# MoE routing in the layer-1 output projection: router logits taken from the rows before layer norm, with the norm's gain folded into the router weights and its bias, mean and scale folded in afterwards

A Trainium2 kernel in Tile, reviewed for correctness before it was run.

## The reference

~~~python
import jax
import jax.numpy as jnp
from jax import lax
import numpy as np
D_MODEL = 1024
BATCH = 1
SEQ = 512
DEPTH = 2
HEAD_DIM = 64
N_HEADS = 8
N_KV = 2
HPG = N_HEADS // N_KV
ATTN_W = N_HEADS * HEAD_DIM
KV_W = N_KV * HEAD_DIM
CONV_CH = D_MODEL - ATTN_W
CONV_W = 3
D_MIX = ATTN_W + CONV_CH
CMP_BLOCK = 32
CMP_STRIDE = 16
CMP_HIDDEN = 256
SEL_BLOCK = 64
SEL_TOPN = 16
WINDOW = 512
WIN_QBLOCK = 128
SEL_QCHUNK = 64
D_FF = 2816
N_EXPERTS = 8
TOP_K = 2
D_FF_EXPERT = 1408
N_DENSE = (DEPTH + 1) // 2
N_MOE = DEPTH // 2
ALPHA = (2 * DEPTH) ** 0.25
BETA = (8 * DEPTH) ** -0.25
LN_EPS = 1e-5
NEG = -1e30
FORCE = 1e9
SPLIT_WIDTHS = (ATTN_W, KV_W, KV_W, KV_W, KV_W, KV_W, KV_W, 3 * N_HEADS, CONV_CH, CONV_CH, CONV_CH)
D_IN = sum(SPLIT_WIDTHS)
kernel_name = 'hymba_nsa_shortconv_deepnorm_moe'
def layer_norm(x, g, b):
    xf = x.astype(jnp.float32)
    mu = jnp.mean(xf, -1, keepdims=True)
    var = jnp.mean(jnp.square(xf - mu), -1, keepdims=True)
    return ((xf - mu) * lax.rsqrt(var + LN_EPS) * g + b).astype(x.dtype)
def compress(k, pos, w1, b1, w2, b2):
    bsz, g, s, dh = k.shape
    ratio = CMP_BLOCK // CMP_STRIDE
    n_cmp = s // CMP_STRIDE - ratio + 1
    blocks = k.reshape(bsz, g, s // CMP_STRIDE, CMP_STRIDE, dh)
    win = jnp.concatenate([blocks[:, :, r:r + n_cmp] for r in range(ratio)], axis=3)
    win = (win + pos).reshape(bsz, g, n_cmp, CMP_BLOCK * dh)
    return jax.nn.gelu(win @ w1 + b1) @ w2 + b2
def cmp_attention(q, kc, vc):
    s_len = q.shape[3]
    n = kc.shape[2]
    t = jnp.arange(s_len)
    ends = jnp.arange(n) * CMP_STRIDE + CMP_BLOCK - 1
    mask = ends[None, :] <= t[:, None]
    sc = jnp.einsum('bghsd,bgnd->bghsn', q, kc).astype(jnp.float32) * HEAD_DIM ** -0.5
    p = jax.nn.softmax(jnp.where(mask, sc, NEG), axis=-1) * mask
    o = jnp.einsum('bghsn,bgnd->bghsd', p.astype(vc.dtype), vc)
    return o, p
def select_blocks(p_cmp, s_len):
    n = p_cmp.shape[-1]
    n_sel = s_len // SEL_BLOCK
    cs = jnp.arange(n) * CMP_STRIDE
    ss = jnp.arange(n_sel) * SEL_BLOCK
    overlap = ((cs[:, None] < ss[None, :] + SEL_BLOCK) & (cs[:, None] + CMP_BLOCK > ss[None, :])).astype(jnp.float32)
    imp = jnp.einsum('bghsn,nj->bgsj', p_cmp, overlap)
    t = jnp.arange(s_len)[:, None]
    j = jnp.arange(n_sel)[None, :]
    cur = t // SEL_BLOCK
    valid = j * SEL_BLOCK <= t
    forced = (j == 0) | (j == cur) | (j == cur - 1)
    score = jnp.where(forced, FORCE, jnp.where(valid, imp, NEG))
    _, idx = lax.top_k(score, min(SEL_TOPN, n_sel))
    return idx
def sel_attention(q, ks, vs, idx):
    bsz, g, hpg, s_len, dh = q.shape
    n_sel = s_len // SEL_BLOCK
    k_top = idx.shape[-1]
    nc = s_len // SEL_QCHUNK
    kb = ks.reshape(bsz, g, n_sel, SEL_BLOCK, dh)
    vb = vs.reshape(bsz, g, n_sel, SEL_BLOCK, dh)
    qc = q.reshape(bsz, g, hpg, nc, SEL_QCHUNK, dh).transpose(3, 0, 1, 2, 4, 5)
    ic = idx.reshape(bsz, g, nc, SEL_QCHUNK, k_top).transpose(2, 0, 1, 3, 4)
    starts = jnp.arange(nc) * SEL_QCHUNK
    gather = jax.vmap(jax.vmap(lambda blk, ix: blk[ix]))
    def chunk(args):
        qq, ii, start = args
        kg = gather(kb, ii)
        vg = gather(vb, ii)
        sc = jnp.einsum('bghqd,bgqkrd->bghqkr', qq, kg).astype(jnp.float32) * HEAD_DIM ** -0.5
        pos = ii[..., None] * SEL_BLOCK + jnp.arange(SEL_BLOCK)
        tq = start + jnp.arange(SEL_QCHUNK)
        mask = (pos <= tq[None, None, :, None, None])[:, :, None]
        sc = jnp.where(mask, sc, NEG).reshape(bsz, g, hpg, SEL_QCHUNK, k_top * SEL_BLOCK)
        p = jax.nn.softmax(sc, axis=-1).reshape(bsz, g, hpg, SEL_QCHUNK, k_top, SEL_BLOCK)
        return jnp.einsum('bghqkr,bgqkrd->bghqd', p.astype(vg.dtype), vg)
    o = lax.map(chunk, (qc, ic, starts))
    return o.transpose(1, 2, 3, 0, 4, 5).reshape(bsz, g, hpg, s_len, dh)
def win_attention(q, kw, vw):
    bsz, g, hpg, s_len, dh = q.shape
    nb = s_len // WIN_QBLOCK
    span = WINDOW // WIN_QBLOCK
    ksz = (span + 1) * WIN_QBLOCK
    padw = ((0, 0), (0, 0), (WINDOW, 0), (0, 0))
    kp = jnp.pad(kw, padw).reshape(bsz, g, nb + span, WIN_QBLOCK, dh)
    vp = jnp.pad(vw, padw).reshape(bsz, g, nb + span, WIN_QBLOCK, dh)
    kband = jnp.concatenate([kp[:, :, i:i + nb] for i in range(span + 1)], axis=3)
    vband = jnp.concatenate([vp[:, :, i:i + nb] for i in range(span + 1)], axis=3)
    qb = q.reshape(bsz, g, hpg, nb, WIN_QBLOCK, dh)
    sc = jnp.einsum('bghnqd,bgnkd->bghnqk', qb, kband).astype(jnp.float32) * HEAD_DIM ** -0.5
    blk = jnp.arange(nb)[:, None, None] * WIN_QBLOCK
    tq = blk + jnp.arange(WIN_QBLOCK)[None, :, None]
    sk = blk - WINDOW + jnp.arange(ksz)[None, None, :]
    mask = (sk <= tq) & (tq - sk < WINDOW) & (sk >= 0)
    p = jax.nn.softmax(jnp.where(mask, sc, NEG), axis=-1)
    o = jnp.einsum('bghnqk,bgnkd->bghnqd', p.astype(vband.dtype), vband)
    return o.reshape(bsz, g, hpg, s_len, dh)
def short_conv(u, b_gate, c_gate, w):
    s_len = u.shape[1]
    z = jnp.pad(c_gate * u, ((0, 0), (CONV_W - 1, 0), (0, 0)))
    y = z[:, 0:s_len] * w[0]
    for i in range(1, CONV_W):
        y = y + z[:, i:i + s_len] * w[i]
    return b_gate * y
def hybrid_mixer(h, w_in, cmp_pos, cmp_w1, cmp_b1, cmp_w2, cmp_b2, conv_w, w_o):
    bsz, s_len, _ = h.shape
    z = h @ w_in
    offsets = np.cumsum(SPLIT_WIDTHS)[:-1].tolist()
    q, kc, vc, ks, vs, kw, vw, gates, u, bg, cg = jnp.split(z, offsets, axis=-1)
    q = q.reshape(bsz, s_len, N_KV, HPG, HEAD_DIM).transpose(0, 2, 3, 1, 4)
    def kv(t):
        return t.reshape(bsz, s_len, N_KV, HEAD_DIM).transpose(0, 2, 1, 3)
    kc_c = compress(kv(kc), cmp_pos[0], cmp_w1[0], cmp_b1[0], cmp_w2[0], cmp_b2[0])
    vc_c = compress(kv(vc), cmp_pos[1], cmp_w1[1], cmp_b1[1], cmp_w2[1], cmp_b2[1])
    o_cmp, p_cmp = cmp_attention(q, kc_c, vc_c)
    idx = select_blocks(p_cmp, s_len)
    o_sel = sel_attention(q, kv(ks), kv(vs), idx)
    o_win = win_attention(q, kv(kw), kv(vw))
    g = jax.nn.sigmoid(gates).reshape(bsz, s_len, 3, N_KV, HPG).transpose(2, 0, 3, 4, 1)[..., None]
    o_attn = g[0] * o_cmp + g[1] * o_sel + g[2] * o_win
    o_attn = o_attn.transpose(0, 3, 1, 2, 4).reshape(bsz, s_len, ATTN_W)
    o_conv = short_conv(u, bg, cg, conv_w)
    return jnp.concatenate([o_attn, o_conv], axis=-1) @ w_o
def swiglu(h, wg, wu, wd):
    return (jax.nn.silu(h @ wg) * (h @ wu)) @ wd
def moe_swiglu(h, w_router, wg, wu, wd):
    logits = (h @ w_router).astype(jnp.float32)
    top_v, top_i = lax.top_k(logits, TOP_K)
    w_top = jax.nn.softmax(top_v, axis=-1)
    gate = jnp.sum(jax.nn.one_hot(top_i, N_EXPERTS, dtype=jnp.float32) * w_top[..., None], axis=-2)
    out = jnp.zeros_like(h)
    for e in range(N_EXPERTS):
        out = out + gate[..., e:e + 1].astype(h.dtype) * swiglu(h, wg[e], wu[e], wd[e])
    return out
def setup_inputs(seed: int = 0) -> dict:
    key = jax.random.key(seed)
    ks = jax.random.split(key, 24)
    def nrm(k, shape, scale):
        return jax.random.normal(k, shape, jnp.float32) * scale
    return {
        'x': nrm(ks[0], (BATCH, SEQ, D_MODEL), 1.0),
        'ln_in_g': 1.0 + nrm(ks[1], (D_MODEL,), 0.02),
        'ln_in_b': nrm(ks[2], (D_MODEL,), 0.02),
        'w_in': nrm(ks[3], (DEPTH, D_MODEL, D_IN), D_MODEL ** -0.5),
        'cmp_pos': nrm(ks[4], (DEPTH, 2, CMP_BLOCK, HEAD_DIM), 0.1),
        'cmp_w1': nrm(ks[5], (DEPTH, 2, CMP_BLOCK * HEAD_DIM, CMP_HIDDEN), (CMP_BLOCK * HEAD_DIM) ** -0.5),
        'cmp_b1': nrm(ks[6], (DEPTH, 2, CMP_HIDDEN), 0.02),
        'cmp_w2': nrm(ks[7], (DEPTH, 2, CMP_HIDDEN, HEAD_DIM), CMP_HIDDEN ** -0.5),
        'cmp_b2': nrm(ks[8], (DEPTH, 2, HEAD_DIM), 0.02),
        'conv_w': nrm(ks[9], (DEPTH, CONV_W, CONV_CH), CONV_W ** -0.5),
        'w_o': nrm(ks[10], (DEPTH, D_MIX, D_MODEL), BETA * D_MIX ** -0.5),
        'ln1_g': 1.0 + nrm(ks[11], (DEPTH, D_MODEL), 0.02),
        'ln1_b': nrm(ks[12], (DEPTH, D_MODEL), 0.02),
        'ln2_g': 1.0 + nrm(ks[13], (DEPTH, D_MODEL), 0.02),
        'ln2_b': nrm(ks[14], (DEPTH, D_MODEL), 0.02),
        'ffn_wg': nrm(ks[15], (N_DENSE, D_MODEL, D_FF), D_MODEL ** -0.5),
        'ffn_wu': nrm(ks[16], (N_DENSE, D_MODEL, D_FF), D_MODEL ** -0.5),
        'ffn_wd': nrm(ks[17], (N_DENSE, D_FF, D_MODEL), BETA * D_FF ** -0.5),
        'moe_router': nrm(ks[18], (N_MOE, D_MODEL, N_EXPERTS), D_MODEL ** -0.5),
        'moe_wg': nrm(ks[19], (N_MOE, N_EXPERTS, D_MODEL, D_FF_EXPERT), D_MODEL ** -0.5),
        'moe_wu': nrm(ks[20], (N_MOE, N_EXPERTS, D_MODEL, D_FF_EXPERT), D_MODEL ** -0.5),
        'moe_wd': nrm(ks[21], (N_MOE, N_EXPERTS, D_FF_EXPERT, D_MODEL), BETA * D_FF_EXPERT ** -0.5),
    }
def reference(x, ln_in_g, ln_in_b, w_in, cmp_pos, cmp_w1, cmp_b1, cmp_w2, cmp_b2, conv_w, w_o,
              ln1_g, ln1_b, ln2_g, ln2_b, ffn_wg, ffn_wu, ffn_wd,
              moe_router, moe_wg, moe_wu, moe_wd):
    h = layer_norm(x, ln_in_g, ln_in_b)
    for l in range(DEPTH):
        m = hybrid_mixer(h, w_in[l], cmp_pos[l], cmp_w1[l], cmp_b1[l], cmp_w2[l], cmp_b2[l],
                         conv_w[l], w_o[l])
        h = layer_norm(ALPHA * h + m, ln1_g[l], ln1_b[l])
        if l % 2 == 0:
            f = swiglu(h, ffn_wg[l // 2], ffn_wu[l // 2], ffn_wd[l // 2])
        else:
            f = moe_swiglu(h, moe_router[l // 2], moe_wg[l // 2], moe_wu[l // 2], moe_wd[l // 2])
        h = layer_norm(ALPHA * h + f, ln2_g[l], ln2_b[l])
    return h
_drawn_inputs = setup_inputs
def setup_inputs(seed=0):
    import zlib
    import numpy as np
    out = dict(_drawn_inputs(seed))
    spreads = {}
    factors = {'cmp_pos': 3.635, 'cmp_b1': 21.726, 'cmp_b2': 7.286}
    for name, (base, spread) in spreads.items():
        noise = np.random.default_rng([zlib.crc32(name.encode()), seed]).standard_normal(out[name].shape)
        drawn = base * np.exp(spread * noise) if base else spread * noise
        out[name] = jnp.asarray(drawn.astype(out[name].dtype))
    for name, factor in factors.items():
        out[name] = (out[name] * factor).astype(out[name].dtype)
    return out
~~~

## The kernel before

This version passed the check below.

Parts that the change does not touch are left out, as marked.

~~~python
from contextlib import ExitStack
import concourse.bass as bass
import concourse.tile as tile
from concourse import mybir
from concourse._compat import with_exitstack
F32 = mybir.dt.float32
F32R = mybir.dt.float32r
BF = mybir.dt.bfloat16
F16 = mybir.dt.float16
I32 = mybir.dt.int32
AF = mybir.ActivationFunctionType
OP = mybir.AluOpType
AX = mybir.AxisListType
PSUM = bass.MemoryType.PSUM
S, D, NT, KD = 512, 1024, 4, 8
DEPTH = 2
ALPHA = (2 * DEPTH) ** 0.25
EPS = 1e-5
NEG = -1e30
D_FF, NF = 2816, 22
NE, FE, NFE = 8, 1408, 11
NC = 31
CAPS = (160, 168, 152, 144, 136, 132, 128, 128)
TURN = (0, 5, 1, 4, 2, 3, 6, 7)
CAP, CH = 168, 80
# ... lines 26 to 33 left out
BANKS = {"mm": 2, "tr": 2, "s": 3, "po": 1}
XS, WS, HS, GS = 2.0 ** 6, 2.0 ** 8, 2.0 ** 5, 2.0 ** 12
C_KC, C_VC, C_KS, C_VS, C_KW, C_VW, C_G, C_U, C_B, C_C = 512, 640, 768, 896, 1024, 1152, 1280, 1304, 1816, 2328
class Trunk:
    def __init__(self, ctx, tc, t, out):
        self.ctx, self.tc, self.nc, self.t, self.out = ctx, tc, tc.nc, t, out
        self.st = {}
    def pool(self, name, bufs=1, space=None, ctx=None):
        kw = {} if space is None else {"space": space}
        return (ctx or self.ctx).enter_context(self.tc.tile_pool(name=name, bufs=bufs, reuse_waits="tile", **kw))
    def setup(self):
# ... lines 45 to 50 left out
        self.h = self.state.tile([128, NT, D], F32, name="h")
        self.gb = self.ring.tile([128, 2, D], F32, name="stage", bufs=3)
# ... lines 53 to 57 left out
        self.eps = c.tile([128, 1], F32, name="eps")
        nc.vector.memset(self.eps, EPS)
        early = self.state.tile([128, 2, 128], I32, name="xl")
        jp, jc = early[:, 0], early[:, 1].rearrange("p (t n) -> p t n", t=NT)
        nc.gpsimd.iota(jp, pattern=[[1, 128]], base=0, channel_multiplier=-1)
        self.ident = c.tile([128, 128], F32, name="ident")
        nc.vector.tensor_scalar(self.ident, jp, 0.0, None, op0=OP.is_equal)
        self.identb = c.tile([128, 128], BF, name="identb")
        nc.vector.tensor_copy(self.identb, self.ident)
        self.cneg = c.tile([128, 128], BF, name="cneg")
        nc.vector.tensor_scalar(self.cneg, jp, 0.0, NEG, op0=OP.is_gt, op1=OP.mult)
        self.fold = c.tile([128, 64], F32, name="fold")
        nc.vector.tensor_tensor(self.fold, self.ident[:, 0:64], self.ident[:, 64:128], op=OP.add)
        nc.gpsimd.iota(jc, pattern=[[-128, NT], [16, 32]], base=31, channel_multiplier=-1)
        self.nneg = c.tile([128, NT, 32], BF, name="nneg")
        nc.vector.tensor_scalar(self.nneg, jc, 0.0, NEG, op0=OP.is_gt, op1=OP.mult)
        self.nkeep = c.tile([128, NT, 32], BF, name="nkeep")
        nc.vector.tensor_scalar(self.nkeep, jc, 0.0, None, op0=OP.is_le)
        self.nkeep8 = c.tile([128, 8, 8], BF, name="nkeep8")
# ... lines 77 to 79 left out
        self.before = c.tile([128, 128], BF, name="before")
        nc.vector.tensor_scalar(self.before, jp, 0.0, None, op0=OP.is_gt)
        self.ones = c.tile([128, 128], BF, name="ones")
        nc.vector.memset(self.ones, 1.0)
        self.slots = c.tile([128, CAP], F16, name="slots")
        nc.gpsimd.iota(self.slots, pattern=[[1, CAP]], base=1, channel_multiplier=0, allow_small_or_imprecise_dtypes=True)
        self.toks = c.tile([128, NT], F16, name="toks")
        nc.gpsimd.iota(self.toks, pattern=[[128, NT]], base=0, channel_multiplier=1, allow_small_or_imprecise_dtypes=True)
        self.dump = c.tile([128, 2], F32, name="dump")
        nc.gpsimd.iota(self.dump, pattern=[[CH, 2]], base=S, channel_multiplier=1, allow_small_or_imprecise_dtypes=True)
    def columns_load(self, ip):
        nc, t = self.nc, self.t
        rows = ip.tile([128, 128], F32, name="rows")
# ... lines 93 to 99 left out
    def columns(self, rows):
        nc = self.nc
        p = self.psum()
        nc.tensor.transpose(p[:, 0:128], rows, self.ident)
        self.cols = self.const.tile([128, 100], F32, name="cols")
        nc.vector.tensor_copy(self.cols, p[:, 0:100])
    def psum(self, tag="mm"):
        return self.ps.tile([128, 512], F32, name=tag, bufs=BANKS[tag])
    def block(self, shape, pieces):
        st = self.ring.tile(list(shape), F32, name="stage", bufs=3)
        for dst, src in pieces(st):
            self.nc.sync.dma_start(dst, src)
        return st
    def split(self, st, n, groups=1, pool=None, bufs=4, eng=None):
        nc = self.nc
        hi, lo = ((pool or self.ring).tile([128, 1024], F32R, name=x, bufs=bufs) for x in ("whi", "wlo"))
        pat = "p (k n) -> p k n" if groups == 1 else "p (k g n) -> p k g n"
        kw = {"n": n} if groups == 1 else {"n": n // groups, "g": groups}
        h, o = (x.rearrange(pat, **kw) for x in (hi, lo))
        nc.scalar.activation(h, st, AF.Copy)
        (eng or nc.vector).tensor_tensor(o, st, h.bitcast(F32), op=OP.subtract)
        return (x.rearrange("p (k n) -> p k n", n=n) for x in (hi, lo))
    def ln_params(self, g, b):
        gb = self.ring.tile([128, 2, D], F32, name="stage", bufs=3)
        self.ln_load(gb, g, b)
        return gb
    def ln_load(self, gb, g, b):
        for i, v in enumerate((g, b)):
            self.nc.sync.dma_start(gb[:, i], bass.AP(tensor=v.tensor, offset=v.offset, ap=[[0, 128], [1, D]]))
    def ln_stats(self, tt, half):
        if half == 0:
            self.st[tt] = self.small.tile([128, 2, 6], F32, name="st")
        self.nc.vector.bn_stats(self.st[tt][:, half], self.h[:, tt, half * 512:(half + 1) * 512])
    def ln_rows(self, x, st, gb):
        nc = self.nc
        m = x.shape[0]
        mv, rs = (self.small.tile([128, n], F32, name=name)[0:m] for name, n in (("mv", 2), ("rs", 1)))
        nc.vector.bn_aggr(mv, st)
        nc.scalar.activation(rs, mv[:, 1:2], AF.Sqrt, bias=self.eps[0:m])
        nc.vector.reciprocal(rs, rs)
        self.rows_scaled(x, mv[:, 0:1], rs, gb)
        return mv
    def ln_norm(self, tt, gb):
        return self.ln_rows(self.h[:, tt], self.st[tt], gb)
    def split_t(self, tt):
        nc = self.nc
        if tt == 0:
            self.xh, self.xl = (self.state.tile([128, KD, S], F32R, name=n) for n in ("xh", "xl"))
        for half in range(2):
            p = self.psum("tr")
            for k in range(4):
                kk = half * 4 + k
                nc.tensor.transpose(p[:, k * 128:(k + 1) * 128], self.h[:, tt, kk * 128:(kk + 1) * 128], self.ident)
            v = p.rearrange("p (k q) -> p k q", k=4)
            hi = self.xh[:, half * 4:half * 4 + 4, tt * 128:(tt + 1) * 128]
            lo = self.xl[:, half * 4:half * 4 + 4, tt * 128:(tt + 1) * 128]
            nc.scalar.activation(hi, v, AF.Copy)
            nc.vector.tensor_tensor(lo, v, hi.bitcast(F32), op=OP.subtract)
    def mm3(self, p, pairs, k0, k1, first=True, last=True, shared=False):
        n = 0
        total = 3 * (k1 - k0)
        for k in range(k0, k1):
            wh, wl, xh, xl = pairs(k)
            for a, b in ((wh, xh), (wh, xl), (wl, xh)):
                self.nc.tensor.matmul(p, a, b, start=first and n == 0, stop=last and n == total - 1,
                                      skip_group_check=shared)
                n += 1
    def proj_t(self, st, groups=1):
        hi, lo = self.split(st, 128, groups)
        p = self.psum()
        self.mm3(p, lambda k: (hi[:, k], lo[:, k], self.xh[:, k], self.xl[:, k]), 0, KD)
        return p
    def proj_first(self, sts, engs=(None,) * 4):
        ws = [tuple(self.split(st, 128, eng=eng)) for st, eng in zip(sts, engs)]
        ps = [self.psum(tag) for tag in ("mm", "mm", "s", "s")]
        for th in range(2):
            q = slice(th * 256, th * 256 + 256)
            for (hi, lo), p in zip(ws, ps):
                self.mm3(p[:, q], lambda k: (hi[:, k], lo[:, k], self.xh[:, k, q], self.xl[:, k, q]), 0, KD)
        return ps
    def rows_out(self, nk, load, act, gb, after):
        banks = [("tr", "tr"), ("mm", "mm"), ("s", "s"), ("s", "po")]
        accs = [[self.psum(t) for t in b] for b in banks]
        held = []
        for k in range(nk):
            if k % 2 == 0:
                st = self.block([128, 2, D], lambda s: load(s, k))
            held.append((k,) + tuple(self.split(st[:, k % 2:k % 2 + 1], D)))
            if k >= nk - 4 and len(held) < 4:
                continue
            def product(tt, half, kk, hi, lo):
                ah, al = act(kk)
                q, c = slice(tt * 128, tt * 128 + 128), slice(half * 512, half * 512 + 512)
                self.mm3(accs[tt][half], lambda _: (ah[:, q], al[:, q], hi[:, 0, c], lo[:, 0, c]), 0, 1,
                         first=kk == 0, last=kk == nk - 1)
            for tt in range(NT):
                for half in range(2):
                    for h in held:
                        product(tt, half, *h)
                    if len(held) == 4:
                        self.residual(tt, half, accs[tt][half])
                        self.ln_stats(tt, half)
                if len(held) == 4:
                    self.ln_norm(tt, gb)
                    after(tt)
            held = []
    def win(self, l, c0, n):
        return self.t["w_in"][l, :, c0:c0 + n].rearrange("(k p) n -> p k n", p=128)
    def mixer(self, l, after):
        nc, tc = self.nc, self.tc
        with ExitStack() as ctx:
            self.mx = self.pool("mx%d" % l, 1, ctx=ctx)
            actx = ctx.enter_context(ExitStack())
            mx = self.ax = self.pool("ax%d" % l, 1, ctx=actx)
            qs = mx.tile([128, 4, 2, S], F32R, name="qs")
            ks = mx.tile([128, 2, 2, S], F32R, name="ks")
            kl = mx.tile([128, 2, 2, S], F32R, name="kl")
            v = mx.tile([128, NT, 256], F32, name="v")
            gates = mx.tile([128, NT, 24], F32, name="gates")
            kbd = mx.tile([128, 64], F32, name="kbd")
            vbd = mx.tile([128, 128], F32, name="vbd")
            ictx = ctx.enter_context(ExitStack())
            ip = self.pool("ip%d" % l, 1, ctx=ictx)
            qt = ip.tile([128, 4, S], F32, name="qt")
            e2 = [ip.tile([128, 16, 2, 32], F32, name="e2_%d" % kv) for kv in range(2)]
            st = self.block([128, KD, 256], lambda s: [(s, self.win(l, C_KC, 256))]) if l else self.st0
            st2 = self.block([128, KD, 256], lambda s: [
                (s[:, :, 0:128], self.win(l, C_KS, 128)), (s[:, :, 128:256], self.win(l, C_KW, 128))])
            pf = self.proj_first([x[:, :, i * 128:i * 128 + 128] for x in (st, st2) for i in range(2)],
                                 ([nc.gpsimd] * 4 if l == 0 else [None] * 4))
            rows = self.columns_load(ip) if l == 0 else None
            for i in range(2):
                for g in range(2):
                    src = pf[2 + i][g * 64:g * 64 + 64]
                    own, other = slice(g * 64, g * 64 + 64), slice(64 - g * 64, 128 - g * 64)
                    nc.scalar.activation(ks[own, i, g], src, AF.Copy)
                    for half in (own, other):
                        nc.vector.tensor_tensor(kl[half, i, g], src, ks[own, i, g].bitcast(F32), op=OP.subtract)
                    nc.scalar.activation(ks[other, i, g], src, AF.Copy)
            if l == 0:
                self.columns(rows)
# ... lines 241 to 255 left out
            for b in range(2):
# ... lines 257 to 267 left out
                if b == 0:
                    self.compress(l, e2, kbd, vbd, ip, 0)
                    sc = ip.tile([128, 2, NT, 4, 32], F32, name="e2_0")
                    m = ip.tile([128, 2, NT, 4], F32, name="cm")
                self.cmp_scores(qt[:, b * 2:b * 2 + 2], kbd, sc[:, b], m[:, b])
            self.compress(l, e2, kbd, vbd, ip, 1)
            st = self.block([128, KD, 256], lambda s: [
                (s[:, :, 0:128], self.win(l, C_VS, 128)), (s[:, :, 128:256], self.win(l, C_VW, 128))])
            stg = ip.tile([128, KD, 24], F32, name="stg")
            nc.sync.dma_start(stg, self.win(l, C_G, 24))
            vh, vl = (self.mx.tile([128, KD, 280], F32R, name=x) for x in ("oh", "ol"))
            for sl, s in ((slice(0, 256), st), (slice(256, 280), stg)):
                nc.scalar.activation(vh[:, :, sl], s, AF.Copy)
                nc.vector.tensor_tensor(vl[:, :, sl], s, vh[:, :, sl].bitcast(F32), op=OP.subtract)
            pct = self.ax.tile([128, 2, S], F32, name="pct")
            for tt in range(NT):
                p = self.psum()
                q = slice(tt * 128, tt * 128 + 128)
                self.mm3(p[:, 0:280], lambda k: (self.xh[:, k, q], self.xl[:, k, q], vh[:, k], vl[:, k]), 0, KD)
                nc.scalar.activation(gates[:, tt], p[:, 256:280], AF.Sigmoid)
                nc.scalar.activation(v[:, tt], p[:, 0:256], AF.Copy)
                own = m[:, :, tt].rearrange("p r (a g) -> p r a g", g=2)
                nc.vector.tensor_tensor(own, own, gates[:, tt, 0:8].rearrange("p (g r a) -> p r a g", g=2, r=2), op=OP.mult)
                x = sc[:, :, tt]
                nc.vector.tensor_tensor(x, x, m[:, :, tt][:, :, :, None].to_broadcast([128, 2, 4, 32]), op=OP.mult)
                if tt % 2 == 0:
                    pt = self.psum("tr").rearrange("p (i r q) -> p i r q", i=2, r=2)
                for r in range(2):
                    nc.tensor.transpose(pt[:, tt % 2, r], sc[:, r, tt].rearrange("p x n -> p (x n)"), self.ident)
                if tt % 2:
                    nc.scalar.activation(pct[:, :, tt * 128 - 128:tt * 128 + 128].rearrange("p r (i q) -> p i r q", i=2), pt,
                                         AF.Copy)
            self.oh, self.ol = (self.mx.tile([128, KD, S], F32R, name=x) for x in ("oh", "ol"))
            ictx.close()
            self.at = self.pool("at%d" % l, 1, ctx=actx)
            with tc.manual_schedule(engines={mybir.EngineType.PE}):
                self.attention(l, qs, ks, kl, v, gates, pct, vbd)
            actx.close()
            self.out_proj(l, after)
    def compress(self, l, e2, kbd, vbd, mx, kv):
        nc = self.nc
        nc.gpsimd.memset((kbd, vbd)[kv], 0.0)
        w2 = mx.tile([128, 2, 2, 64], F32, name="w2", bufs=2)
        for r in range(2):
            nc.sync.dma_start(w2[:, :, r], self.t["cmp_w2"][l, kv].rearrange("(m p) d -> p m d", p=128))
        w1s = [self.block([128, 8, 256], lambda s: [(s, self.t["cmp_w1"][l, kv, half * 1024:(half + 1) * 1024]
                                                      .rearrange("(c p) n -> p c n", p=128))]) for half in range(2)]
        ph = self.psum("s")
        for c in range(16):
            r = c % 2 * 64
            nc.tensor.matmul(ph[r:r + 64, 0:256], e2[kv][:, c].rearrange("p g n -> p (g n)"), w1s[c // 8][:, c % 8],
                             start=c < 2, stop=c > 13, skip_group_check=True)
        part = mx.tile([128, 256], F32, name="part", bufs=1)
        nc.scalar.activation(part, ph[:, 0:256], AF.Copy)
        pt = self.psum("s").rearrange("p (m c) -> p m c", m=2)
        hid = mx.tile([128, 2, 64], F32, name="hid", bufs=2)
        for m in range(2):
            nc.tensor.matmul(pt[:, m, 0:64], part[:, m * 128:(m + 1) * 128], self.fold, start=True, stop=True)
            bias = self.small.tile([128, 1], F32, name="cb")
            b0 = 88 + (l * 2 + kv) * 2 + m
            nc.vector.tensor_tensor(bias, pt[:, m, 31:32], self.cols[:, b0:b0 + 1], op=OP.add)
            nc.scalar.activation(hid[:, m], pt[:, m, 0:64], AF.Gelu_apprx_tanh, bias=bias)
        p = self.psum("s")
        if kv == 0:
            for m in range(2):
                nc.tensor.matmul(p[:, 0:64], w2[:, m].rearrange("p r d -> p (r d)"),
                                 hid[:, m], start=m == 0, stop=m == 1)
            b2 = self.cols[:, 96 + l * 2:97 + l * 2]
# ... lines 336 to 338 left out
        else:
            b2 = mx.tile([128, 64], F32, name="b2")
# ... lines 341 to 367 left out
    def attention(self, l, qs, ks, kl, v, gates, pct, vbd):
# ... lines 369 to 375 left out
        for unit in [(a, br) for a in range(4) for br in range(2)] + [None]:
            if unit is not None:
                a, br = unit
                p = mx.tile([128, 2, 1280], F32, name="p", bufs=2)
                m, z = (mx.tile([128, 2, 4], F32, name=x, bufs=2) for x in ("m", "z"))
# ... lines 381 to 422 left out
        for _ in fill:
            pass
    def scores(self, a, br, g, blocks, sp, qs, ks, kl, p, m, z, offs):
        nc = self.nc
        qi = {i: slice(i * 128, i * 128 + 128) for i in blocks}
# ... lines 428 to 440 left out
    def conv_steps(self, l):
# ... lines 442 to 452 left out
        def product():
# ... lines 454 to 456 left out
            for k in range(0, KD, 2):
                self.mm3(p, lambda k: (hi[:, k], lo[:, k], self.xh[:, k], self.xl[:, k]), k, k + 2,
                         first=k == 0, last=k == KD - 2)
                yield
            out.append(p)
        for j in range(4):
            out = []
            y = mx.tile([128, S], F32, name="y", bufs=1)
            z = mx.tile([128, S + 2], F32, name="zc", bufs=1)
            yield from product()
            nc.scalar.activation(y, out[0], AF.Copy)
            yield from product()
            nc.gpsimd.memset(z[:, 0:2], 0.0)
# ... lines 470 to 472 left out
            for i in (1, 2):
                nc.vector.scalar_tensor_tensor(y, z[:, i:i + S], w[i], y, op0=OP.mult, op1=OP.add)
            yield from product()
            nc.vector.tensor_tensor(y, out[2], y, op=OP.mult)
            nc.scalar.activation(self.oh[:, 4 + j], y, AF.Copy)
            nc.vector.tensor_tensor(self.ol[:, 4 + j], y, self.oh[:, 4 + j].bitcast(F32), op=OP.subtract)
    def residual(self, tt, half, p):
        x = self.h[:, tt, half * 512:(half + 1) * 512]
        self.nc.vector.scalar_tensor_tensor(x, x, ALPHA, p, op0=OP.mult, op1=OP.add)
    def out_proj(self, l, after):
        gb = self.ln_params(self.t["ln1_g"][l], self.t["ln1_b"][l])
        wo = self.t["w_o"][l]
        with ExitStack() as ctx:
            more = self.pool("wo%d" % l, 1, ctx=ctx)
            ws = []
            for k in range(0, KD, 2):
# ... lines 489 to 491 left out
                else:
                    src = [(0, wo[k * 128:k * 128 + 256].rearrange("(a p) n -> p a n", p=128))]
                st = self.block([128, 2, D], lambda s: [(s[p:p + x.shape[0]], x) for p, x in src])
                for a in range(2):
                    ws.append(tuple(self.split(st[:, a:a + 1], D, **({"pool": more, "bufs": KD - 1} if k + a else {}))))
            for tt in range(NT):
                q = slice(tt * 128, tt * 128 + 128)
                accs = [self.psum(("mm", "s")[tt % 2]) for _ in range(2)]
                for half in range(2):
                    c = slice(half * 512, half * 512 + 512)
                    for k, (hi, lo) in enumerate(ws):
                        self.mm3(accs[half], lambda _: (self.oh[:, k, q], self.ol[:, k, q], hi[:, 0, c], lo[:, 0, c]), 0, 1,
                                 first=k == 0, last=k == KD - 1)
                for half in range(2):
                    self.residual(tt, half, accs[half])
                    self.ln_stats(tt, half)
                self.ln_norm(tt, gb)
                after(tt)
    def ffn(self, l):
        nc = self.nc
        i0 = l // 2
        wg, wu, wd = (self.t[n][i0] for n in ("ffn_wg", "ffn_wu", "ffn_wd"))
        with ExitStack() as ctx:
            fp = self.pool("ffn%d" % l, 1, ctx=ctx)
            hh = fp.tile([128, NF, S], F32R, name="hh")
            hl = fp.tile([128, NF, S], F32R, name="hl")
            for b in range(NF // 2):
                cs = slice(b * 256, b * 256 + 256)
                sp = [self.block([128, KD, 256], lambda s: [(s, w[:, cs].rearrange("(k p) n -> p k n", p=128))])
                      for w in (wg, wu)]
                cols = [st[:, :, j * 128:j * 128 + 128] for j in range(2) for st in sp]
                ps = self.proj_first(cols) if b == 0 else None
                for j in range(2):
                    f = b * 2 + j
                    g = fp.tile([128, S], F32, name="g", bufs=2)
                    nc.scalar.activation(g, ps[2 * j] if ps else self.proj_t(cols[2 * j]), AF.Silu)
                    nc.vector.tensor_tensor(g, ps[2 * j + 1] if ps else self.proj_t(cols[2 * j + 1]), g, op=OP.mult)
                    nc.scalar.activation(hh[:, f], g, AF.Copy)
                    nc.vector.tensor_tensor(hl[:, f], g, hh[:, f].bitcast(F32), op=OP.subtract)
            gb = self.ln_params(self.t["ln2_g"][l], self.t["ln2_b"][l])
            self.rows_out(NF, lambda s, k: [(s, wd[k * 128:k * 128 + 256].rearrange("(a p) n -> p a n", p=128))],
                          lambda k: (hh[:, k], hl[:, k]), gb, self.split_t)
    def route(self, l, mp):
        nc, t = self.nc, self.t
        self.wr = mp.tile([128, KD, NE], F32, name="wr")
        nc.sync.dma_start(self.wr, t["moe_router"][l // 2].rearrange("(k p) e -> p k e", p=128))
        for name in ("lg", "gate", "mark"):
            setattr(self, name, mp.tile([128, NT, NE], F32, name=name))
        self.selb = mp.tile([128, NT, NE], BF, name="selb")
        self.idx = mp.tile([128, NE, 2], I32, name="idx")
        self.dst = mp.tile([128, NE, 2], I32, name="dst")
        self.sgate = mp.tile([128, NE, 2], F32, name="sgate")
    def route_tile(self, tt):
        nc = self.nc
        if tt == 0:
            self.xt = self.state.tile([128, KD, S], F32, name="xh")
            room = self.state.tile([128, KD * S], F32, name="xl")
            n16, n32 = NE * NT * CAP // 2, NT * CAPS[0]
            self.oh16 = room[:, 0:n16].bitcast(F16).rearrange("p (e t j) -> p e t j", e=NE, t=NT)
            self.oh32 = room[:, n16:n16 + n32].rearrange("p (t j) -> p t j", t=NT)
        xt = self.xt
        q = slice(tt * 128, tt * 128 + 128)
        if tt == NT - 1:
            self.first = [self.psum(tag) for tag in ("mm", "mm", "s")]
            for u in range(NT - 1):
                self.first_rows(u)
        for half in range(2):
            p = self.psum("tr")
            for k in range(4):
                kk = half * 4 + k
                nc.tensor.transpose(p[:, k * 128:(k + 1) * 128], self.h[:, tt, kk * 128:(kk + 1) * 128], self.ident)
            v = p.rearrange("p (k q) -> p k q", k=4)
            self.routed = [nc.scalar.activation(xt[:, half * 4:half * 4 + 4, q], v, AF.Copy)]
        p = self.psum("po")
        for k in range(KD):
            nc.tensor.matmul(p[:, 0:NE], xt[:, k, q], self.wr[:, k], start=k == 0, stop=k == KD - 1)
        lg, sel = self.lg[:, tt], self.selb[:, tt]
        nc.vector.tensor_copy(lg, p[:, 0:NE])
        other = lg[:, None, :].to_broadcast([128, NE, NE])
        own = lg[:, :, None].to_broadcast([128, NE, NE])
        a = self.small.tile([128, NE, NE], F32, name="ra", bufs=1)
        b = self.small.tile([128, NE, NE], F32, name="rb", bufs=1)
        nc.vector.tensor_tensor(a, other, own, op=OP.is_equal)
        nc.vector.tensor_tensor(a, a, self.nkeep8, op=OP.mult)
        nc.vector.tensor_tensor(b, other, own, op=OP.is_gt)
        nc.vector.tensor_tensor(a, a, b, op=OP.add)
        rank = self.small.tile([128, NE], F32, name="rank")
        nc.vector.tensor_reduce(rank, a, axis=AX.X, op=OP.add)
        nc.vector.tensor_scalar(sel, rank, 1.5, None, op0=OP.is_lt)
        p = self.psum("po")
        for u in range(tt + 1):
            nc.tensor.matmul(p[:, 0:NE], self.before if u == tt else self.ones, self.selb[:, u], start=u == 0, stop=u == tt)
        nc.vector.scalar_tensor_tensor(self.mark[:, tt], p[:, 0:NE], 1.0, sel, op0=OP.add, op1=OP.mult)
        self.routed.append(nc.vector.tensor_scalar(self.oh32[:, tt], self.slots[:, 0:CAPS[0]], self.mark[:, tt, 0:1], None,
                                                   op0=OP.is_equal))
        if tt == NT - 1:
            self.first_rows(tt)
    def first_rows(self, tt):
        for k in range(KD):
            p = self.first[k // 3][:, k % 3 * CAPS[0]:(k % 3 + 1) * CAPS[0]]
            self.nc.tensor.matmul(p, self.h[:, tt, k * 128:k * 128 + 128], self.oh32[:, tt], start=tt == 0 and k % 3 == 0,
                                  stop=tt == NT - 1 and (k % 3 == 2 or k == KD - 1), skip_group_check=True)
    def order(self, mp):
        nc = self.nc
        p = self.psum("po")
        for u in range(NT):
            nc.tensor.matmul(p[:, 0:NE], self.ones, self.selb[:, u], start=u == 0, stop=u == NT - 1)
        c = mp.tile([128, NE], F32, name="count")
        nc.vector.tensor_copy(c, p[:, 0:NE])
        nc.vector.memset(c[:, 0:1], 2.0 * S)
        a, b, pick = (mp.tile([128, NE, NE], F32, name=x) for x in ("oa", "ob", "pick"))
        other, own = c[:, None, :].to_broadcast([128, NE, NE]), c[:, :, None].to_broadcast([128, NE, NE])
        nc.vector.tensor_tensor(a, other, own, op=OP.is_equal)
        nc.vector.tensor_tensor(a, a, self.nkeep8, op=OP.mult)
        nc.vector.tensor_tensor(b, other, own, op=OP.is_gt)
        nc.vector.tensor_tensor(a, a, b, op=OP.add)
        nc.vector.tensor_reduce(c, a, axis=AX.X, op=OP.add)
        nc.vector.scalar_tensor_tensor(pick, c[:, None, :].to_broadcast([128, NE, NE]), 1.0,
                                       self.slots[:, 0:NE][:, :, None].to_broadcast([128, NE, NE]),
                                       op0=OP.add, op1=OP.is_equal)
        one = slice(0, 1)
        nc.vector.scalar_tensor_tensor(b[one], self.slots[one, 0:NE][:, None, :].to_broadcast([1, NE, NE]), -1.0, pick[one],
                                       op0=OP.add, op1=OP.mult)
        ids = mp.tile([1, NE], F32, name="ids")
        nc.vector.tensor_reduce(ids, b[one], axis=AX.X, op=OP.add)
        idi = mp.tile([1, NE], I32, name="idi")
        nc.vector.tensor_copy(idi, ids)
# ... lines 619 to 623 left out
        self.place = mp.tile([128, NT, NE], F32, name="place")
        self.sorted(self.place, self.mark, mp)
    def sorted(self, dst, src, mp):
        nc = self.nc
        x = mp.tile([128, NT, NE, NE], F32, name="byrank")
# ... lines 629 to 635 left out
    def gates(self, mp):
        nc = self.nc
        g, bc = self.gate, lambda x: x[:, :, None].to_broadcast([128, NT, NE])
        m = mp.tile([128, NT], F32, name="gm")
# ... lines 640 to 646 left out
        r = [mp.tile([128, NT, NE], F32, name="gr%d" % i) for i in range(2)]
# ... lines 648 to 654 left out
    def slot_data(self, e):
# ... lines 656 to 666 left out
        x = self.small.tile([128, 2, 5], F32, name="sg")[0:n, 0:nh]
# ... lines 668 to 677 left out
    def gather(self, e):
        x = self.mp.tile([128, 2, D], F32, name="x")
# ... lines 680 to 685 left out
    def gather_t(self, e, xs):
        nc, mp = self.nc, self.mp
        cap = CAPS[e]
        eh, el = (mp.tile([128, KD * CAP], F16, name=x, bufs=2)[:, 0:KD * cap].rearrange("p (k j) -> p k j", k=KD)
# ... lines 690 to 700 left out
    def eblock(self, shape, src):
# ... lines 702 to 705 left out
        st = pool.tile(list(shape), F32, name=name, bufs=bufs)
        self.nc.sync.dma_start(st, src)
        return st
    def split16(self, st):
        n, w = st.shape[1], st.shape[2]
        hi, lo = (self.ring.tile([128, 2048], F16, name=x, bufs=4) for x in ("whi", "wlo"))
# ... lines 712 to 745 left out
    def expert_gate(self, parts):
        g = self.mp.tile([128, 6 * CAP], F32, name="eg", bufs=1)
# ... lines 748 to 750 left out
    def expert_hidden(self, parts, g):
        nc = self.nc
        hh, hl = (self.mp.tile([128, 6 * CAP], F16, name=x, bufs=2) for x in ("ehh", "ehl"))
# ... lines 754 to 790 left out
    def expert_rows(self, e, ys):
        nc = self.nc
        yr = self.mp.tile([128, D], F32, name="yr", bufs=2)
# ... lines 794 to 801 left out
    def expert_end(self, e, ys):
        nc, mp = self.nc, self.mp
        cap = CAPS[e]
        yt = mp.tile([128, KD * CAP], F32, name="yt", bufs=1)
# ... lines 806 to 812 left out
    def expert_out(self, e, yt):
        nc = self.nc
        for r, (s, n) in enumerate(chunks(e)):
            yr = self.mp.tile([128, D], F32, name="yr", bufs=2)[0:n]
# ... lines 817 to 824 left out
    def row_stats(self, x):
        st = self.small.tile([128, 2, 6], F32, name="st")[0:x.shape[0]]
        for half in range(2):
            self.nc.vector.bn_stats(st[:, half], x[:, half * 512:(half + 1) * 512])
        return st
    def rows_scaled(self, x, mean, rs, gb):
        m = x.shape[0]
        self.nc.vector.scalar_tensor_tensor(x, x, mean, gb[0:m, 0], op0=OP.subtract, op1=OP.mult)
        self.nc.vector.scalar_tensor_tensor(x, x, rs, gb[0:m, 1], op0=OP.mult, op1=OP.add)
    def moe(self, l):
# ... lines 835 to 840 left out
        self.aux = mp.tile([128, NT, NE, 5], F16, name="aux")
# ... lines 842 to 846 left out
        for r in range(2):
            nc.gpsimd.dma_start(self.abuf[S + r * CAP // 2:S + (r + 1) * CAP // 2], self.h[0:CAP // 2, r])
        def roots(rs, mv):
            nc.scalar.activation(rs, mv[:, :, 1:2], AF.Sqrt, bias=self.eps[0:rs.shape[0]], scale=ALPHA ** 2)
            nc.vector.reciprocal(rs, rs)
            nc.vector.tensor_scalar(rs, rs, ALPHA, None, op0=OP.mult)
        self.bad = mp.tile([128, NT + 3], F32, name="bad")
        over = mp.tile([128, NT, NE], F32, name="over")
# ... lines 855 to 858 left out
        end = self.state.tile([128, 4, D], F32, name="xl")
# ... lines 860 to 863 left out
        mv = mp.tile([128, NT, 2], F32, name="mv4")
        st2 = self.small.tile([128, 2, 6], F32, name="st")
# ... lines 866 to 902 left out
        with self.tc.issue_after(self.low.ins):
            for tt in range(NT):
                nc.vector.bn_aggr(mv[:, tt], self.row_stats(self.h[:, tt]))
            rs = self.small.tile([128, NT, 1], F32, name="rs4")
# ... lines 907 to 917 left out
        mv2 = mp.tile([nl, nh, 2], F32, name="mv2")
        nc.vector.bn_aggr(mv2[:, 0], st2)
        nc.vector.tensor_tensor(self.bad[0:nl, NT + 1:NT + 1 + nh], mv2[:, :, 1], mv2[:, :, 1], op=OP.not_equal)
        rs2 = self.small.tile([nl, nh, 1], F32, name="rs2")
        roots(rs2, mv2)
        bad = self.small.tile([128, 1], F32, name="badsum")
        nc.vector.tensor_reduce(bad, self.bad, axis=AX.X, op=OP.add)
        bb = self.small.tile([128, 1], BF, name="badb")
# ... lines 926 to 928 left out
        flag = mp.tile([1, 1], I32, name="flag")
# ... lines 930 to 938 left out
    def moe_general(self, l):
        nc, tc = self.nc, self.tc
        i0 = l // 2
        with ExitStack() as ctx:
            gp = self.pool("gen%d" % l, 1, ctx=ctx)
            xt = self.state.tile([128, KD, S], F32, name="xh")
            acc = self.state.tile([128, NT, D], F32, name="xl")
            gbuf = ctx.enter_context(tc.tile_pool(name="gd%d" % l, bufs=1, space=bass.MemoryType.DRAM)).tile(
                [NE, 128, NT], F32, name="gbuf")
            gates = gp.tile([128, NE, NT], F32, name="gates")
# ... lines 949 to 959 left out
            with tc.For_i(0, NE, 1) as e:
                gt = gp.tile([128, NT], F32, name="gt")
                nc.sync.dma_start(gt, gbuf[bass.ds(e, 1)].rearrange("o p t -> (o p) t"))
                with tc.For_i(0, FE, 128) as f:
                    wt = self.ring.tile([128, 2, KD, 128], F32, name="stage", bufs=3)
# ... lines 965 to 968 left out
                    w2 = self.ring.tile([128, D], F32, name="whi", bufs=4)
# ... lines 970 to 974 left out
                    hid = gp.tile([128, S], F32, name="ghid")
                    nc.scalar.activation(hid, pg, AF.Silu)
                    nc.vector.tensor_tensor(hid, pu, hid, op=OP.mult)
                    for tt in range(NT):
                        for half in range(2):
                            p = self.psum("s")
                            c = slice(half * 512, half * 512 + 512)
                            nc.tensor.matmul(p, hid[:, tt * 128:(tt + 1) * 128], w2[:, c], start=True, stop=True)
                            nc.vector.scalar_tensor_tensor(acc[:, tt, c], p, gt[:, tt:tt + 1], acc[:, tt, c],
                                                           op0=OP.mult, op1=OP.add)
            gb = self.ln_params(self.t["ln2_g"][l], self.t["ln2_b"][l])
            for tt in range(NT):
                x = self.h[:, tt]
                nc.vector.scalar_tensor_tensor(x, x, ALPHA, acc[:, tt], op0=OP.mult, op1=OP.add)
                for half in range(2):
                    self.ln_stats(tt, half)
                self.ln_norm(tt, gb)
                self.store(tt)
    def run(self):
        self.ps = self.pool("ps", 1, PSUM)
        self.setup()
        gb = self.gb
        for tt in range(NT):
            for half in range(2):
                self.ln_stats(tt, half)
            self.ln_norm(tt, gb)
            self.split_t(tt)
        for l in range(DEPTH):
            if l % 2 == 0:
                self.mixer(l, self.split_t)
                self.ffn(l)
            else:
                rp = self.pool("route%d" % l)
                dp = self.ctx.enter_context(self.tc.tile_pool(name="moed%d" % l, bufs=1, space=bass.MemoryType.DRAM))
                self.hbuf = dp.tile([S, D], F32, name="hbuf")
                self.abuf = dp.tile([S + CAP, D], F32, name="abuf")
                self.route(l, rp)
                def after(tt):
                    for rows in (self.hbuf, self.abuf):
                        self.nc.gpsimd.dma_start(rows[tt * 128:(tt + 1) * 128], self.h[:, tt])
                    self.route_tile(tt)
                self.mixer(l, after)
                self.moe(l)
@with_exitstack
def hymba_trunk(ctx: ExitStack, tc: tile.TileContext, t, out: bass.AP):
    Trunk(ctx, tc, t, out).run()
_INS = ['x', 'ln_in_g', 'ln_in_b', 'w_in', 'cmp_pos', 'cmp_w1', 'cmp_b1', 'cmp_w2', 'cmp_b2', 'conv_w', 'w_o',
        'ln1_g', 'ln1_b', 'ln2_g', 'ln2_b', 'ffn_wg', 'ffn_wu', 'ffn_wd', 'moe_router', 'moe_wg', 'moe_wu', 'moe_wd']
_OUTS = [((1, 512, 1024), 'float32')]
def kernel(**inputs):
    import numpy as _np
    import concourse.bacc as _bacc
    import concourse.tile as _tile
    from concourse import mybir as _mybir
    from concourse.bass_utils import run_bass_kernel_spmd as _run
    nc = _bacc.Bacc("TRN2", target_bir_lowering=False, num_devices=1)
    arrays, args = {}, {}
    for name in _INS:
        a = _np.ascontiguousarray(inputs[name])
        arrays[f"in_{name}_dram"] = a
        args[name] = nc.dram_tensor(f"in_{name}_dram", a.shape, _mybir.dt.from_np(a.dtype), kind="ExternalInput").ap()
    outs = [nc.dram_tensor(f"out_{i}_dram", shape, _mybir.dt.from_np(_np.dtype(dtype)), kind="ExternalOutput").ap()
            for i, (shape, dtype) in enumerate(_OUTS)]
    with _tile.TileContext(nc) as tc:
        hymba_trunk(tc, args, outs[0])
    r = _run(nc, [arrays], core_ids=[0])
    return r.results[0]["out_0_dram"]
~~~

## The change

The change starts the router earlier. Instead of waiting for the normalised rows, it multiplies the gain into the router weights once, transposes each half of the residual rows as soon as that half exists, and accumulates the logits between the output-projection matmuls. Mean, inverse deviation and bias are then applied to the eight logits with two small vector instructions. Ranking and slot marking run before the full-width normalisation of the row tile, so the order of the experts is known sooner.

~~~diff
--- before.py
+++ after.py
@@ -129,19 +129,21 @@
     def ln_stats(self, tt, half):
         if half == 0:
             self.st[tt] = self.small.tile([128, 2, 6], F32, name="st")
         self.nc.vector.bn_stats(self.st[tt][:, half], self.h[:, tt, half * 512:(half + 1) * 512])
-    def ln_rows(self, x, st, gb):
+    def ln_rows(self, x, st, gb, between=None):
         nc = self.nc
         m = x.shape[0]
         mv, rs = (self.small.tile([128, n], F32, name=name)[0:m] for name, n in (("mv", 2), ("rs", 1)))
         nc.vector.bn_aggr(mv, st)
         nc.scalar.activation(rs, mv[:, 1:2], AF.Sqrt, bias=self.eps[0:m])
         nc.vector.reciprocal(rs, rs)
+        if between is not None:
+            between(mv[:, 0:1], rs)
         self.rows_scaled(x, mv[:, 0:1], rs, gb)
         return mv
-    def ln_norm(self, tt, gb):
-        return self.ln_rows(self.h[:, tt], self.st[tt], gb)
+    def ln_norm(self, tt, gb, between=None):
+        return self.ln_rows(self.h[:, tt], self.st[tt], gb, between)
     def split_t(self, tt):
         nc = self.nc
         if tt == 0:
             self.xh, self.xl = (self.state.tile([128, KD, S], F32R, name=n) for n in ("xh", "xl"))
@@ -204,9 +206,9 @@
                     after(tt)
             held = []
     def win(self, l, c0, n):
         return self.t["w_in"][l, :, c0:c0 + n].rearrange("(k p) n -> p k n", p=128)
-    def mixer(self, l, after):
+    def mixer(self, l, after, routed=False):
         nc, tc = self.nc, self.tc
         with ExitStack() as ctx:
             self.mx = self.pool("mx%d" % l, 1, ctx=ctx)
             actx = ctx.enter_context(ExitStack())
@@ -302,9 +304,9 @@
             self.at = self.pool("at%d" % l, 1, ctx=actx)
             with tc.manual_schedule(engines={mybir.EngineType.PE}):
                 self.attention(l, qs, ks, kl, v, gates, pct, vbd)
             actx.close()
-            self.out_proj(l, after)
+            self.out_proj(l, after, routed)
     def compress(self, l, e2, kbd, vbd, mx, kv):
         nc = self.nc
         nc.gpsimd.memset((kbd, vbd)[kv], 0.0)
         w2 = mx.tile([128, 2, 2, 64], F32, name="w2", bufs=2)
@@ -478,9 +480,9 @@
             nc.vector.tensor_tensor(self.ol[:, 4 + j], y, self.oh[:, 4 + j].bitcast(F32), op=OP.subtract)
     def residual(self, tt, half, p):
         x = self.h[:, tt, half * 512:(half + 1) * 512]
         self.nc.vector.scalar_tensor_tensor(x, x, ALPHA, p, op0=OP.mult, op1=OP.add)
-    def out_proj(self, l, after):
+    def out_proj(self, l, after, routed):
         gb = self.ln_params(self.t["ln1_g"][l], self.t["ln1_b"][l])
         wo = self.t["w_o"][l]
         with ExitStack() as ctx:
             more = self.pool("wo%d" % l, 1, ctx=ctx)
@@ -501,12 +503,19 @@
                     c = slice(half * 512, half * 512 + 512)
                     for k, (hi, lo) in enumerate(ws):
                         self.mm3(accs[half], lambda _: (self.oh[:, k, q], self.ol[:, k, q], hi[:, 0, c], lo[:, 0, c]), 0, 1,
                                  first=k == 0, last=k == KD - 1)
+                        if routed and half and k == KD // 2:
+                            self.logits(tt, 0)
+                    if routed:
+                        self.residual(tt, half, accs[half])
+                if routed:
+                    self.logits(tt, 1)
                 for half in range(2):
-                    self.residual(tt, half, accs[half])
+                    if not routed:
+                        self.residual(tt, half, accs[half])
                     self.ln_stats(tt, half)
-                self.ln_norm(tt, gb)
+                self.ln_norm(tt, gb, (lambda mean, rs: self.route_tile(tt, mean, rs)) if routed else None)
                 after(tt)
     def ffn(self, l):
         nc = self.nc
         i0 = l // 2
@@ -534,40 +543,61 @@
     def route(self, l, mp):
         nc, t = self.nc, self.t
         self.wr = mp.tile([128, KD, NE], F32, name="wr")
         nc.sync.dma_start(self.wr, t["moe_router"][l // 2].rearrange("(k p) e -> p k e", p=128))
+        self.wsum = mp.tile([128, 2, NE], F32, name="wsum")
+        with ExitStack() as ctx:
+            tp = self.pool("rt%d" % l, 1, ctx=ctx)
+            gb = tp.tile([128, 2, KD], F32, name="gbc")
+            for i, n in enumerate(("ln1_g", "ln1_b")):
+                nc.sync.dma_start(gb[:, i], t[n][l].rearrange("(k p) -> p k", p=128))
+            ones = tp.tile([128, 128], F32, name="ones32")
+            nc.vector.memset(ones, 1.0)
+            x = tp.tile([128, 2, NE, KD], F32, name="gw")
+            own = self.wr.rearrange("p k e -> p e k")
+            for i in range(2):
+                nc.vector.tensor_tensor(x[:, i], own, gb[:, i][:, None, :].to_broadcast([128, NE, KD]), op=OP.mult)
+            nc.vector.tensor_copy(own, x[:, 0])
+            s = tp.tile([128, 2, NE], F32, name="gs")
+            nc.vector.tensor_reduce(s, x, axis=AX.X, op=OP.add)
+            p = self.psum("po")
+            nc.tensor.matmul(p[:, 0:2 * NE], ones, s.rearrange("p i e -> p (i e)"), start=True, stop=True)
+            nc.vector.tensor_scalar(self.wsum[:, 0], p[:, 0:NE], -1.0, None, op0=OP.mult)
+            nc.vector.tensor_copy(self.wsum[:, 1], p[:, NE:2 * NE])
         for name in ("lg", "gate", "mark"):
             setattr(self, name, mp.tile([128, NT, NE], F32, name=name))
         self.selb = mp.tile([128, NT, NE], BF, name="selb")
         self.idx = mp.tile([128, NE, 2], I32, name="idx")
         self.dst = mp.tile([128, NE, 2], I32, name="dst")
         self.sgate = mp.tile([128, NE, 2], F32, name="sgate")
-    def route_tile(self, tt):
-        nc = self.nc
-        if tt == 0:
+    def logits(self, tt, half):
+        nc = self.nc
+        if tt == 0 and half == 0:
             self.xt = self.state.tile([128, KD, S], F32, name="xh")
             room = self.state.tile([128, KD * S], F32, name="xl")
             n16, n32 = NE * NT * CAP // 2, NT * CAPS[0]
             self.oh16 = room[:, 0:n16].bitcast(F16).rearrange("p (e t j) -> p e t j", e=NE, t=NT)
             self.oh32 = room[:, n16:n16 + n32].rearrange("p (t j) -> p t j", t=NT)
         xt = self.xt
         q = slice(tt * 128, tt * 128 + 128)
-        if tt == NT - 1:
+        ks = range(half * 4, half * 4 + 4)
+        p = self.psum("tr")
+        for k in ks:
+            nc.tensor.transpose(p[:, k % 4 * 128:(k % 4 + 1) * 128], self.h[:, tt, k * 128:(k + 1) * 128], self.ident)
+        self.routed = [nc.scalar.activation(xt[:, half * 4:half * 4 + 4, q], p.rearrange("p (k q) -> p k q", k=4), AF.Copy)]
+        if half == 0:
+            self.lp = self.psum("po")
+        for k in ks:
+            nc.tensor.matmul(self.lp[:, 0:NE], xt[:, k, q], self.wr[:, k], start=k == 0, stop=k == KD - 1)
+        if tt == NT - 1 and half:
             self.first = [self.psum(tag) for tag in ("mm", "mm", "s")]
             for u in range(NT - 1):
                 self.first_rows(u)
-        for half in range(2):
-            p = self.psum("tr")
-            for k in range(4):
-                kk = half * 4 + k
-                nc.tensor.transpose(p[:, k * 128:(k + 1) * 128], self.h[:, tt, kk * 128:(kk + 1) * 128], self.ident)
-            v = p.rearrange("p (k q) -> p k q", k=4)
-            self.routed = [nc.scalar.activation(xt[:, half * 4:half * 4 + 4, q], v, AF.Copy)]
-        p = self.psum("po")
-        for k in range(KD):
-            nc.tensor.matmul(p[:, 0:NE], xt[:, k, q], self.wr[:, k], start=k == 0, stop=k == KD - 1)
+    def route_tile(self, tt, mean, rs):
+        nc = self.nc
         lg, sel = self.lg[:, tt], self.selb[:, tt]
-        nc.vector.tensor_copy(lg, p[:, 0:NE])
+        nc.vector.scalar_tensor_tensor(lg, self.wsum[:, 0], mean, self.lp[:, 0:NE], op0=OP.mult, op1=OP.add)
+        nc.vector.scalar_tensor_tensor(lg, lg, rs, self.wsum[:, 1], op0=OP.mult, op1=OP.add)
         other = lg[:, None, :].to_broadcast([128, NE, NE])
         own = lg[:, :, None].to_broadcast([128, NE, NE])
         a = self.small.tile([128, NE, NE], F32, name="ra", bufs=1)
         b = self.small.tile([128, NE, NE], F32, name="rb", bufs=1)
@@ -583,10 +613,8 @@
             nc.tensor.matmul(p[:, 0:NE], self.before if u == tt else self.ones, self.selb[:, u], start=u == 0, stop=u == tt)
         nc.vector.scalar_tensor_tensor(self.mark[:, tt], p[:, 0:NE], 1.0, sel, op0=OP.add, op1=OP.mult)
         self.routed.append(nc.vector.tensor_scalar(self.oh32[:, tt], self.slots[:, 0:CAPS[0]], self.mark[:, tt, 0:1], None,
                                                    op0=OP.is_equal))
-        if tt == NT - 1:
-            self.first_rows(tt)
     def first_rows(self, tt):
         for k in range(KD):
             p = self.first[k // 3][:, k % 3 * CAPS[0]:(k % 3 + 1) * CAPS[0]]
             self.nc.tensor.matmul(p, self.h[:, tt, k * 128:k * 128 + 128], self.oh32[:, tt], start=tt == 0 and k % 3 == 0,
@@ -1009,12 +1037,13 @@
                 self.hbuf = dp.tile([S, D], F32, name="hbuf")
                 self.abuf = dp.tile([S + CAP, D], F32, name="abuf")
                 self.route(l, rp)
                 def after(tt):
+                    if tt == NT - 1:
+                        self.first_rows(tt)
                     for rows in (self.hbuf, self.abuf):
                         self.nc.gpsimd.dma_start(rows[tt * 128:(tt + 1) * 128], self.h[:, tt])
-                    self.route_tile(tt)
-                self.mixer(l, after)
+                self.mixer(l, after, True)
                 self.moe(l)
 @with_exitstack
 def hymba_trunk(ctx: ExitStack, tc: tile.TileContext, t, out: bass.AP):
     Trunk(ctx, tc, t, out).run()
~~~

## The check

The check is the build for the chip, then a run in the instruction-level simulator with its race detector on. The run must end, and the outputs must be finite and agree with the reference within bounds. The ways it can end:

A. it passes
B. a data race: two accesses to the same memory (SBUF, PSUM or DRAM) that nothing orders, a PSUM bank conflict among them
C. a semaphore race: a wait that different increments can meet, or an increment or clear that is not ordered with a wait and can change what the wait sees
D. deadlock or hang: instructions wait on each other for ever, whether the build finds the cycle, the simulator stops, or the run times out
E. NaN or inf turns up in an output or on the way
F. wrong values: finite, but they differ from the reference by more than the check allows
G. a read of memory that was never written or still holds another tile's data, or an access out of bounds
H. the build refuses the kernel: no space, an operand or instruction that the hardware rules do not allow, or a check of the builder such as low-precision accumulation
I. the chip stops the program with an error

## The review, before the run

**Algebra.** The reference logit is `sum(((h-mean)*rs*g + b)*w)`. The new code forms `lp = sum(h*g*w)`, then `wsum[:,0]*mean + lp` with `wsum[:,0] = -sum(g*w)`, then `*rs + wsum[:,1]` with `wsum[:,1] = sum(b*w)`. These agree. Both products read `own` before `tensor_copy(own, x[:, 0])` overwrites `wr`. The all-ones matmul sums over partitions and gives every partition the same 16 values.

**Numerics.** Operands stay fp32. The rows are `ALPHA*h + m`, so the mean is small and `wsum` is of order one; nothing large cancels. An extra logit error near 1e-6 is far below a likely smallest gap between second and third logit over 512 tokens.

**Raw versus normalised `h`.** `logits(tt, 0)` sits in half 1 at `k == KD // 2`, after `residual(tt, 0, ...)`. `logits(tt, 1)` follows the second residual. `rows_scaled` overwrites `h` only after `between`, so the transposes and `bn_stats` read raw rows, and Tile tracks the write after read. `first_rows` needs normalised rows. For u = 0..2 they are finished, and tile 3 was moved into `after`, behind `ln_norm`. The `hbuf`/`abuf` copies also stay behind it.

**Bank `po` (one slot).** `lp` opens at k=0 and closes at k=7 in the second call. Between the calls only the rest of `accs[1]` and a residual run; neither allocates `po`. `route_tile` reads `lp` into `lg` before its own `psum("po")` is written. As the Trainium skill's "PSUM — Partial Sum Buffer" states, a starting matmul clears written-bits only in its own bank and quadrants. The interleaved `accs[1]` and `tr` work is in other banks and cannot disturb the open sum.

**Other banks.** At tt=3 `accs` holds two of three `s` slots, and `first` takes `mm`, `mm`, `s`. Both `mm` slots were released by the tt=2 residuals. Each `first` bank uses at most 3*160 = 480 columns. Slot order follows code order, with no circular wait.

**`xh`/`xl` reuse.** `xt` is now allocated inside tile 0 of the projection. The old `xh`/`xl` are last read in attention and convolution; the projection reads `oh`/`ol`. `xt` now holds raw rows, which would matter if another reader existed. Visible users are only the logits, and `moe_general` allocates its own `xt`. `wr` has no other visible reader.

**`self.routed`.** After tile 3 it is still the half-1 activation plus the `oh32` instruction, as before. Both now precede the last normalisation, but data edges still order anything that needs `h`.

**Shapes and operands.** `x` is [128,2,8,8], reduced to [128,2,8]. The correction has one PSUM tensor input (`lp`), with `mean` as a pointer scalar, so the one-PSUM-input rule holds. All operands start at partition 0. Every new tile is written before it is read.

**Call paths.** Layer 0 passes `routed=False`, keeping its old residual placement. The lambda is called within its own trip, so it sees the right `tt`.

**Space.** `wsum` adds 64 bytes that stay. The `rt` pool is about 1.2 KB and closes before the mixer pools open. Allocating in an outer pool after an inner one has precedent in `self.mx.tile`.

**Least trusted place.** `t[n][l].rearrange("(k p) -> p k", p=128)` loads with a last-dimension step of 128 elements. The Trainium skill's "DMA: Bandwidth & Descriptors" says such a copy lowers to one descriptor per element. That is 1024 per load, about 64 per engine when spread over 16, far below the 65,535 limit. It is slow but legal, unless the builder demands an explicit permission. The tight SBUF budget of layer 1 is the second doubt.

Chances: A 80%, B 2%, C 0.5%, D 3%, E 0.5%, F 5%, G 1.5%, H 7%, I 0.5%.

Forecast: A

## The result

The version passed the check. It also gave the right result on a Trainium2 chip.

## Why

**Raw rows against normalised rows.** The logits need the rows before the norm, while `first_rows` needs them after it. `logits(tt, 0)` stands after `residual(tt, 0, ...)`, and `logits(tt, 1)` after the second residual. Both come before `self.ln_norm(tt, ...)`, whose `rows_scaled` overwrites `h` in place. Tile tracks those reads and writes of `h`, so the transposes finish before the overwrite.

At tt = 3, `first_rows(u)` for u = 0, 1, 2 reads tiles that are already normalised. The call for tile 3 was taken out of the end of `route_tile`, which now runs inside `between`. It was put into `after` as `if tt == NT - 1: self.first_rows(tt)`. Left where it was, it would have gathered raw rows for the last 128 tokens of the expert held in `oh32` (not run).

**Each residual once.** The new `if routed: self.residual(...)` is paired with `if not routed:` in the later loop. Without that guard, layer 1 would scale by `ALPHA` and add the projection twice (not run). Layer 0 keeps the old placement.

**The folded norm.** The two instructions give `(wsum0*mean + lp)*rs + wsum1`, with `wsum0 = -sum(g*w)` and `wsum1 = sum(b*w)`. In exact arithmetic this equals the logit of the normalised row. Both products read `own` before `nc.vector.tensor_copy(own, x[:, 0])` rewrites `wr`. With the copy one product earlier, the bias term would have become `sum(b*g*w)` (not run).

**The single `po` bank.** `lp` starts at k = 0 in the half-0 call and stops at k = 7 in the half-1 call, so it stays open across the last three of the eight k steps of `accs[1]`, the second residual and the half-1 transposes. Nothing in that gap asks for `po`.

In code order the holder `lp` comes first, then its reader (the first `scalar_tensor_tensor` into `lg`), then the next `po` tile for the prefix counts. That later tile waits for a reader that stands before it. A `po` tile written inside the gap would have waited for a reader placed after it in the code, with the closing matmuls of `lp` also after it (not run; whether Tile would have reordered its way out is not shown).

Matmuls on the `accs` and transposes into `tr` run while `lp` is open. They use other banks, so they cannot clear its written-bits.

**Slots at tt = 3.** The accumulators use `mm` at tt = 0 and 2, and `s` at tt = 1 and 3. When `first` takes `mm`, `mm`, `s`, the tt = 2 residuals have already read both `mm` tiles. The tt = 3 accumulators hold at most two of the three `s` slots. Each `first` bank uses at most 3 × 160 = 480 of 512 columns, and within a bank the starting matmul is still the first one issued.

**`xh` and `xl`.** `xt` now takes the slot during tile 0 of the projection, earlier than before. The projection reads `oh` and `ol`, and the shown readers of the old `xh` and `xl` stand ahead of `out_proj`.

**What is not settled.** The runs show that the result lies within bounds. They do not show how close any token's second and third logits are, so the margin against a changed expert choice is unknown. The users of `self.routed` lie in lines left out; the list has the same two members as before. Whether the change saves time is not shown.

## On a chip

The check counts a PSUM bank conflict as a data race, and none was found. The simulator pass left open whether the chip's arithmetic would move a close router decision; nothing shown says that it differs from the simulator's. The reported Trainium2 run gave the right result for the inputs it used.

## The review in hindsight

The forecast was right. The deciding step was the paragraph on raw and normalised `h`: "`first_rows` needs normalised rows. For u = 0..2 they are finished, and tile 3 was moved into `after`, behind `ln_norm`." That is a place where this kind of change can go wrong, and the two lines that the diff moved settle it for tile 3. The account of `po`, with `lp` open over two calls and no other `po` tile between them, closed the deadlock and lost-sum suspicions in the same way.

Two steps were thinner than their wording. "far below a likely smallest gap between second and third logit over 512 tokens" is an estimate: no logit gap was worked out, so the passing run carries that point. "Slot order follows code order, with no circular wait" was stated with the releasing reader named for `mm`, but not for `s`. The complete argument also notes that each waiting tile's earlier holder has its last reader ahead of the waiter in the code.

The place named as least trusted, the strided load of the gain and bias, was accepted by the build. The descriptor count given for it, 64 per engine, follows from 8 × 128 elements over 16 engines.

## What to carry to other kernels

When a step is moved ahead of an in-place update, list every reader of that buffer and decide for each whether it needs the old or the new contents; then check that each one stands on the correct side of the overwrite. When a PSUM sum is split over two calls, look for any tile of the same tag between its first matmul and its last reader, and for any starting matmul in its bank. When a normalisation is folded into weights, check the order in which the weights are read and overwritten as well as the algebra.
